# A change to a kernel

A Trainium2 kernel in raw Bass. Each change is traced through the code before it is run; then its result is given, and at the end why.

## The inputs

From the reference program:

~~~python
D_MODEL = 1024
BATCH = 1
SEQ = 1024
DEPTH = 2
DEC_BATCH = 8
DEC_SEQ = 4
PAST_LEN = 8192
PAGE_SIZE = 128
MIX_W = D_MODEL
N_MIXERS = 4
BRANCH_W = MIX_W // N_MIXERS
S5_CH = 16
S5_GROUPS = BRANCH_W // S5_CH
S5_STATE = 64
HGRN_HEADS = 4
HGRN_DK = 64
HGRN_DV = BRANCH_W // HGRN_HEADS
MLSTM_HEADS = 4
MLSTM_DH = BRANCH_W // MLSTM_HEADS
RET_HEADS = 4
RET_DK = 32
RET_DV = BRANCH_W // RET_HEADS
ROPE_BASE = 10000.0
CHUNK = 64
EPS = 1e-6
LOGI_PAD = -1e30
PROJ_SIZES = (
    BRANCH_W, BRANCH_W,
    HGRN_HEADS * HGRN_DK, HGRN_HEADS * HGRN_DK, BRANCH_W, BRANCH_W,
    BRANCH_W, BRANCH_W, BRANCH_W, BRANCH_W, MLSTM_HEADS, MLSTM_HEADS, BRANCH_W,
    RET_HEADS * RET_DK, RET_HEADS * RET_DK, BRANCH_W, BRANCH_W,
)
D_IN = sum(PROJ_SIZES)
kernel_name = 'hymba_style_s5_hgrn2_mlstm_retnet_step'
~~~

The reference program's inputs, by name, type and shape:

~~~text
x_prompt: float32 [1, 1024, 1024]
x_sample: float32 [8, 4, 1024]
state_s5_re: float32 [2, 8, 16, 64]
state_s5_im: float32 [2, 8, 16, 64]
state_hgrn: float32 [2, 8, 4, 64, 64]
state_mlstm_C: float32 [2, 8, 4, 64, 64]
state_mlstm_n: float32 [2, 8, 4, 64]
state_mlstm_m: float32 [2, 8, 4]
state_ret: float32 [2, 8, 4, 32, 64]
norm_w: float32 [2, 1024]
w_in: float32 [2, 1024, 3592]
w_out: float32 [2, 1024, 1024]
final_norm_w: float32 [1024]
s5_lambda_re: float32 [2, 16, 64]
s5_lambda_im: float32 [2, 16, 64]
s5_B_re: float32 [2, 16, 64, 16]
s5_B_im: float32 [2, 16, 64, 16]
s5_C_re: float32 [2, 16, 16, 64]
s5_C_im: float32 [2, 16, 16, 64]
s5_D: float32 [2, 256]
s5_log_dt: float32 [2, 16]
s5_w_glu: float32 [2, 256, 256]
hgrn_lb_logits: float32 [2, 256]
mlstm_b_i: float32 [2, 4]
mlstm_b_f: float32 [2, 4]
~~~

## The kernel

This version passes the check below. Parts that the changes do not touch are left out, as marked.

~~~python
from contextlib import ExitStack
import numpy as np
import concourse.bass as bass
from concourse import mybir
F32 = mybir.dt.float32
F32R = mybir.dt.float32r
U8 = mybir.dt.uint8
ALU = mybir.AluOpType
ACT = mybir.ActivationFunctionType
AX = mybir.AxisListType.X
P = 128
D = 1024
KT = D // P
SEQ, DEPTH, NB, DSEQ = 1024, 2, 8, 4
PAST = 8192
HALF = SEQ // 2
TS = NB * DSEQ
W = HALF + TS
WP = HALF + P
CH = 128
NCH = HALF // CH
WC = 264
D_IN = 3592
EPS = 1e-6
BLOCKS = [
    ("hg_f", 768, 256, "ch", "a"), ("hg_i", 1024, 256, "tok", "a"),
    ("hg_q", 512, 256, "ch", "av"), ("hg_g", 1280, 256, "tok", "av"),
    ("ml_ifg", 2560, 264, "tok", "av"),
    ("ml_q", 1536, 256, "ch", "a"), ("ml_k", 1792, 256, "ch", "a"),
# ... lines 30 to 33 left out
BLOCK = {b[0]: b for b in BLOCKS}
class Signal:
    def __init__(self, nc, ctx, name, keys, unit=1):
        self.sem = ctx.enter_context(nc.semaphore(name))
        self.name, self.unit, self.fired, self.keys = name, unit, set(), list(keys)
        self.value = {k: unit * (i + 1) for i, k in enumerate(self.keys)}
    def inc(self, key):
        assert key in self.value and key not in self.fired, (self.name, key)
        self.fired.add(key)
        return self.sem, self.unit
    def at(self, key):
        return self.sem, self.value[key]
class Chain:
    def __init__(self, nc, ctx, name):
        self.sem, self.n = ctx.enter_context(nc.semaphore(name)), 0
    def inc(self):
        self.n += 1
        return self.sem, 1
    def now(self):
        return self.sem, self.n
class Bank:
    def __init__(self, nc, ctx, name, uses, tensor):
        self.t = tensor
        self.full = Signal(nc, ctx, name + "_full", uses)
        self.free = Signal(nc, ctx, name + "_free", uses)
    def claim(self, pe, key):
        i = self.full.keys.index(key)
        if i:
            pe.wait_ge(*self.free.at(self.full.keys[i - 1]))
def pieces_of_block(n, name):
    odd = n % 2
    kinds = ([(j, m) for j in range(2) for m in range(1 + odd)] if BLOCK[name][3] == "ch"
             else [(t,) for t in [NCH] * odd + list(range(NCH))])
    return [(n, name) + k for k in kinds]
def weave(a, b):
    def groups(steps):
        out = []
        for x in steps:
            if out and (x[0][0] in ("final", "prenorm") or x[1] in ("A0", "AX", "A1", "P", "Q", "N", "u", "store", "e2", "e3", "b", "va", "vb", "wa", "wb") or x[1] is None or isinstance(x[1], tuple) and x[1][0] == "take"):
                out[-1].append(x)
            else:
                out.append([x])
        return out
    a, b = groups(a), groups(b)
    out, i, j = [], 0, 0
    while i < len(a) or j < len(b):
        if j >= len(b) or (i < len(a) and i * len(b) <= j * len(a)):
            out += a[i]
            i += 1
        else:
            out += b[j]
            j += 1
    return out
def spread(a, b):
    at = [i for i, x in enumerate(a) if isinstance(x[1], tuple) and x[1][0] != "take"]
    out = []
    for i, x in enumerate(a):
        out.append(x)
        out += [y for j, y in enumerate(b) if at[j * len(at) // len(b)] == i]
    return out
def long_piece(k):
    return BLOCK[k[1]][3] == "ch" and k[0] % 2 == 0
def make_plan(parts):
    passes = range(2 * DEPTH)
    def project(n, br, after=None):
        out, late = [], []
        for b in BLOCKS:
            if b[0][:2] == br and br in parts:
                ks = pieces_of_block(n, b[0])
                for k in ks:
                    out += [(("proj", n, b[0]), ("mm", k))] + late
                    if long_piece(k):
                        out += [(("proj", n, b[0]), ("mm2", k))]
                    late = [(("proj", n, b[0]), ("take", k))]
                late += (after or {}).get(b[0], [])
        return out + late
    def mix(n, br):
        if br not in parts:
            return []
        cs, out = range(NCH + n % 2), []
        if br == "hg":
            out += [((br, n, 0), x) for x in ("A0", "AX", "A1")]
            for c in cs:
                more = c + 1 in cs
                out += [((br, n, c), "B0")]
                out += [((br, n, c + 1), "A0")] * more
                out += [((br, n, c), "P")]
                out += [((br, n, c + 1), "AX")] * more
                out += [((br, n, c), "Q")]
                out += [((br, n, c - 1), "D")] * (c > 0)
                out += [((br, n, c), "I")] * (c == NCH)
                out += [((br, n, c), "C")]
                out += [((br, n, c + 1), "A1")] * more
                out += [((br, n, c), "N")]
                out += [((br, n, c), "S")] * (c == NCH)
            out += [((br, n, cs[-1]), "D")]
            return out
        for c in cs:
            out.append(((br, n, c), "B0"))
            if c:
                out.append(((br, n, c - 1), "D"))
            out += [((br, n, c), "I")] * (c == NCH)
            out += [((br, n, c), "C"), ((br, n, c), "N")]
            out += [((br, n, c), "S")] * (c == NCH)
        return out + [((br, n, cs[-1]), "D")]
    def norm(n):
        out = []
        for t in range(NCH + n % 2):
            ahead = [t + 1] if n == 0 else [NCH] if t == 1 else []
            out += [(("prenorm", n), u) for u in ([0] if n == t == 0 else []) + ahead if u < NCH + n % 2]
            out.append((("norm", n), t))
        return out
    def with_rows(half, n):
        out, i = [], 0
        for x in half:
            out.append(x)
            if isinstance(x[1], tuple) and x[1][0] != "take":
                if 1 <= i <= NCH:
                    out.append((("prenorm", n), i - 1))
                i += 1
        return out
    def outs(n):
        return [(("out", n), (n, b, t)) for b in range(4) for t in range(NCH + n % 2)]
    def s5set(l):
        return [(("s5set", l), x) for x in ("e", "e2", "e3", "b", "va", "vb", "wa", "wb") + SET_PIECES + ("s",)] if "s5" in parts else []
    def s5(n, stages):
        return [(("s5", n), x) for x in stages] if "s5" in parts else []
    def s5_beside(n):
        todo = project(n + 1, "hg")
        out = s5(n, "w")
        def upto(name, count):
            while todo and count:
                count -= todo[0][1][0] != "take" and todo[0][0][2] == name
                out.append(todo.pop(0))
        upto("hg_f", 4)
        upto("hg_i", 3 if n % 2 == 0 else 4)
        out.append((("hgpre", n + 1), None))
        out.extend(s5(n, "y"))
        upto("hg_q", 1)
        out.extend(s5(n, "s"))
        upto("hg_q", 2)
        out.extend(s5(n, "g"))
        upto("hg_q", 1)
        upto("hg_g", 2)
        return out + s5(n, "z") + todo
    first = norm(0)
    if "s5" in parts:
        first = first[:3] + [(("s5set", 0), "p")] + first[3:] + [(("s5set", 0), "p2"), (("s5set", 0), "p3")]
    head = mix(0, "hg")
    k = head.index((("hg", 0, 0), "B0")) if head else 0
    plan = first + spread(project(0, "hg", {"hg_f": [(("hgpre", 0), None)]}), s5set(0)[:8]) + head[:1] + s5set(0)[8:12] + head[1:k] + s5set(0)[12:]
    head = head[k:]
    filler = []
    for n in passes:
        plan += weave(head, filler + project(n, "ml", {"ml_ifg": [(("mlpre", n), None)]}))
        plan += [(("mlpre", n), "store")] if "ml" in parts else []
        beside = project(n, "rt")
        for t in range(NCH) if n + 1 not in passes and beside else ():
            k = beside.index((("proj", n, "rt_v"), ("mm", (n, "rt_v", t))))
            beside.insert(k + 1, (("final",), t))
        plan += weave(mix(n, "ml"), beside)
        half = project(n, "s5", {"s5_x": s5(n, "u")})
        if n + 1 in passes:
            plan += weave(mix(n, "rt"), with_rows(half, n + 1) + norm(n + 1))
            plan += s5_beside(n)
            head = mix(n + 1, "hg")
            filler, rest = outs(n), s5set(1) if n == 0 else []
            if rest:
                filler = spread(filler[:13], rest[:8]) + filler[13:14] + rest[8:10] + filler[14:15] + rest[10:12] + filler[15:] + rest[12:]
        else:
            done = [(("final",), t) for t in range(2 * NCH + 1)]
            a = [(("last",), (0,) + k) for k in LAST_ORDER]
            m = mix(n, "rt")
            k = m.index((("rt", n, NCH), "I")) if m else 0
            plan += weave(m[:k], half + a[:6])
            plan += s5(n, "w") + a[6:9] + s5(n, ["w2"]) + a[9:12] + s5(n, ["w3"]) + a[12:14] + m[k:k + 1] + s5(n, "y") + a[14:15] + m[k + 1:] + s5(n, "s") + a[15:17]
            plan += s5(n, "g") + a[17:18] + s5(n, "z") + a[18:]
            for t in range(NCH + 1):
                plan += [(("last",), (1, b, t)) for b in range(4)] + done[NCH + t:NCH + t + 1]
    return plan
SET_PIECES = ("t0", "t1", "t2", "t3", "k0", "k1")
LAST_ORDER = [(b, t) for b in (0, 1) for t in range(3)] + [(b, t) for b in (0, 1) for t in (3, 4)] + [(b, t) for b in (2, 3) for t in range(NCH + 1)]
LEVELS = [64, 32, 16, 8, 4, 2, 1]
NL = len(LEVELS)
SLEV = [2, 1]
DLEV = [16, 8, 4, 2, 1]
DB = 32
CONST = {}
def constants():
    p = np.arange(P)[:, None]
    t = np.arange(P)[None, :]
    same = (np.arange(TS)[:, None] // DSEQ == np.arange(TS)[None, :] // DSEQ)
    tri = np.arange(TS)[None, :] >= np.arange(TS)[:, None]
    first = np.ones(W + TS, np.float32)
    first[0:HALF:CH] = 0
    first[HALF::DSEQ] = 0
    parts = {
        "ident": np.eye(P),
        "reset": np.broadcast_to(first, (P, W + TS)),
        "causal": t >= p,
        "cneg": np.where(t >= p, 0.0, -1e30),
        "causal_s": same & tri,
        "cneg_s": np.where(same & tri, 0.0, -1e30),
        "selj": np.stack([(np.arange(4)[:, None] == 2 * j + (np.arange(P) >= 64)[None, :]) for j in range(2)], 1).reshape(4, -1),
        "headsel": np.arange(P)[:, None] // 64 == np.arange(2)[None, :],
        "halfpi": np.full((P, 1), np.pi / 2),
        "gam": (1 - 2.0 ** (-5.0 - p // 32)) ** np.array([[CH, DSEQ]]),
        "bmask": np.arange(TS)[:, None] // DSEQ == np.arange(NB)[None, :],
    }
    at, cols = 0, []
    for k, a in parts.items():
# ... lines 245 to 249 left out
        cols.append(full)
    masks = np.zeros((P, len(DLEV) * 16 + DB), np.float32)
    u = np.arange(16)
    for i, w in enumerate(DLEV):
        masks[:, i * 16:(i + 1) * 16] = (p % DB // (2 * w) == u // w) & (p % (2 * w) < w)
    masks[:, len(DLEV) * 16:] = p % DB == np.arange(DB)
    rot = np.zeros((2, P, 4, W), np.float32)
    inv = (np.float32(10000.0) ** (-np.arange(16, dtype=np.float32) / np.float32(16)))
# ... lines 258 to 268 left out
def trunk_kernel(nc, inp, out, parts=("hg", "ml", "rt", "s5")):
    plan = make_plan(parts)
    ctx = ExitStack()
    with ctx:
        def sb(name, shape, dt=F32):
            return ctx.enter_context(nc.sbuf_tensor(name, shape, dt))
        def signal(name, keys, unit=1):
            return Signal(nc, ctx, name, keys, unit)
        def tiles_of(n):
            return range(NCH + n % 2)
        def chunk_len(c):
            return CH if c < NCH else TS
        def cols(c):
            return slice(c * CH, c * CH + chunk_len(c))
        def outs_of(n):
            return [(n, b, t) for b in range(4) for t in tiles_of(n)]
# ... lines 285 to 289 left out
        in_blocks = [s[1:] for s in steps if s[0] == "proj"]
        pieces = [part[1] for s, part in plan if s[0] == "proj" and part[0] == "mm"]
        out_pieces = [k for s in steps if s[0] == "out" for k in outs_of(s[1])]
        w_loads, proj_uses = [], []
        for s, part in plan:
# ... lines 295 to 306 left out
            elif s[0] == "last":
                if part[0] == 0 and part[1] < 2 and part[2] == 0:
                    w_loads.append((2 * DEPTH - 1, "wo", part[1]))
                proj_uses.append(s + part)
        bank_of = {k: i % 3 for i, k in enumerate(proj_uses)}
        wslot = {k: i % 2 for i, k in enumerate(w_loads)}
        hslot = {k: i % 2 for i, k in enumerate(in_blocks)}
        oslot = {k: i % 3 for i, k in enumerate(out_pieces)}
        last_piece = {b: [k for k in pieces if k[:2] == b][-1] for b in in_blocks}
        mixes = [s for s in steps if s[0] in ("hg", "ml", "rt")]
        pres = [s for s in steps if s[0] in ("hgpre", "mlpre")]
        def decayed_q(c):
            return ex.rearrange("p (a x) -> p a x", a=2) if c < NCH else hq2[:, :, 2 * HALF:2 * W]
        def mix_rows(br, n):
            if br == "hg" and n % 2:
                return [8, 9]
            return {"s5": [0, 1], "hg": [2, 3], "ml": [4, 5], "rt": [6, 7]}[br]
        def mix_order(n):
            return [k for br in ("s5", "hg", "ml", "rt") for k in mix_rows(br, n)]
# ... lines 326 to 361 left out
        psum = ctx.enter_context(nc.psum_tensor("psum", [P, 8, 512], F32))
        PB = [Bank(nc, ctx, f"proj{i}", [k for k in proj_uses if bank_of[k] == i], psum[:, i, :]) for i in range(3)]
# ... lines 364 to 369 left out
        def C(name):
            at, rows, width = CONST[name]
            return const[0:rows, at:at + width]
        ident = C("ident")
        with nc.sbuf_tensor("tail_x", [P, 2 * D], F32) as tail_x:
# ... lines 375 to 378 left out
        with nc.sbuf_tensor("tail_w", [P, 2, KT, WC], F32) as tail_w:
# ... lines 380 to 392 left out
        ST = sb("ST", [P, 4, CH])
# ... lines 394 to 403 left out
        QE = sb("QE", [P, NL, 2, CH])
# ... lines 405 to 411 left out
        class Carve:
            def __init__(self, name, size):
                self.t, self.at, self.size, self.name = sb(name, [P, size]), 0, size, name
            def take(self, *shape, rows=P):
                n = int(np.prod(shape))
                v = self.t[0:rows, self.at:self.at + n]
                self.at += n
                assert self.at <= self.size, (self.name, self.at)
                if len(shape) > 1:
                    names = "abcd"[:len(shape)]
                    v = v.rearrange(f"p ({' '.join(names)}) -> p {' '.join(names)}", **dict(zip(names[1:], shape[1:])))
                return v
        R1, R2 = Carve("r1", 8480), Carve("r2", 10200)
        cm_wide = R1.take(inp["c_masks"].shape[1])
        R1.at = 0
        hq, hk, hcum = R1.take(2 * W), R1.take(2 * W), R1.take(2 * W)
        hv, hgate = R1.take(5, 256), R1.take(5, 256)
        at = R1.at
        E = R1.take(10, 2 * CH)
        R1.at = at
        hf, hu = R1.take(2 * W), R1.take(2 * W)
        R1.at = 0
        rq, rk = R1.take(4, W), R1.take(W)
        rv, rgate = R1.take(5, 256), R1.take(5, 256)
        at = R1.at
        rtab, rtmp = R1.take(4, W), R1.take(2, HALF)
        R1.at = at
# ... lines 439 to 443 left out
        G_, SP_, M_, WK_, A_ = range(5)
        R2.at = 0
# ... lines 446 to 448 left out
        at = R2.at
        ct = [R2.take(8 * 9 * 16) for _ in range(2)]
        R2.at = at
        cWT = R2.take(8, 2, P)
        cK = cW.rearrange("p r q s c -> p (r q s c)")[0:16, :].rearrange("p (g x) -> p g x", g=16)
        R2.at = 0
        ux, U = R2.take(2, W), R2.take(16, 72)
        sG = R2.take(2, 8, 64)
        at = R2.at
        sX, sE = R2.take(2, 8, 65), R2.take(2, 8, 64)
        R2.at = at
        yT = R2.take(2, W)
        R2.at = at + 8 * 65 * 2 + 1024
        sMx = R2.take(16 * P)
        sWT, sT = sMx.rearrange("p (q r x) -> p q r x", q=8, r=2), sMx.rearrange("p (g x) -> p g x", g=16)
        at = R2.at
        sV = R2.take(2, 8, P)
        R2.at = at
        stmp = [R2.take(8, 64) for _ in range(2)]
        R2.at = at
        yg = R2.take(2, W)
        R2.at = at + 2048
# ... lines 471 to 485 left out
        Tm = nc.dram_tensor("Tm", (DEPTH, 16, P, P), F32, kind="Internal").ap()
        WTm = nc.dram_tensor("WTm", (DEPTH, P, 16 * P), F32, kind="Internal").ap()
        VTm = nc.dram_tensor("VTm", (DEPTH, P, 2, 8, P), F32, kind="Internal").ap()
        Em = nc.dram_tensor("Em", (DEPTH, P, 1024), F32, kind="Internal").ap()
        ud = nc.dram_tensor("ud", (256, W), F32, kind="Internal").ap()
        vexp = [QE.rearrange("p l a t -> p (l a t)")[0:TS, 768 + 512 * i:1280 + 512 * i] for i in range(2)]
        gate_of = {"hg": hgate, "rt": rgate, "ml": mgate}
        x1 = nc.dram_tensor("x1", (SEQ + TS, D), F32, kind="Internal").ap()
        x2 = nc.dram_tensor("x2", (SEQ + TS, D), F32, kind="Internal").ap()
        LAST = 2 * DEPTH - 1
# ... lines 496 to 499 left out
        def tail_block(t, b):
            return tail_rows[t][0:chunk_len(t), b // 2, b % 2 * 256:b % 2 * 256 + 256]
        def tail_weights(b):
            if b < 2:
                return wraw[:, wslot[(LAST, "wo", b)], :, 0:256]
            return tail_w[:, hslot[(LAST, ("s5_x", "s5_g")[b - 2])], :, 0:256]
        def x_rows(x, n, t):
            return x[n % 2 * HALF + t * P:n % 2 * HALF + (t + 1) * P, :] if t < NCH else x[SEQ:SEQ + TS, :]
        def x_src(n, t):
            if n >= 2:
                return x_rows(x1, n, t)
            return x_rows(inp["x_prompt"][0], n, t) if t < NCH else inp["x_sample"].rearrange("b s d -> (b s) d")
# ... lines 512 to 529 left out
        wlo_done = signal("wlo_done", [b + (g,) for b in in_blocks for g in range(4)])
        th_keys = [k for k in pieces if BLOCK[k[1]][4] == "av"]
        th_done = signal("th_done", th_keys)
        xo_in = [signal(f"xo_in{s}", [k for k in out_pieces if oslot[k] == s], 16) for s in range(3)]
# ... lines 534 to 594 left out
        def piece_psum(key):
            if BLOCK[key[1]][3] == "ch":
                c0, width = (0, HALF) if key[0] % 2 == 0 else ((0, HALF // 2), (HALF // 2, W - HALF // 2))[key[3]]
                return PB[bank_of[key]].t[:, 0:width], c0, width
            return PB[bank_of[key]].t[:, 0:BLOCK[key[1]][2]], key[2], P if key[2] < NCH else TS
        def tiled(key):
            return BLOCK[key[1]][3] == "tok" and key[2] == NCH
        def columns(key, lo, hi):
            if not tiled(key):
                return [(PB[bank_of[key]].t[:, lo:hi], slice(0, hi - lo))]
            w = BLOCK[key[1]][2] // 4
            cuts = [(g, max(lo, g * w), min(hi, (g + 1) * w)) for g in range(4)]
            return [(PB[bank_of[key]].t[TS * g:TS * g + TS, a - g * w:b - g * w], slice(a - lo, b - lo)) for g, a, b in cuts if a < b]
        def before(keys, key, back=1):
            i = keys.index(key)
            return keys[i - back] if i >= back else None
        def slot_before(k):
            return before([q for q in all_tiles if tslot[q] == tslot[k]], k)
# ... lines 613 to 615 left out
        def split_after(s, part):
            if s[0] == "norm":
                return part == 1 and s[1] == 0
            i = None
            if s[0] == "proj" and part == ("mm", pieces_of_block(*s[1:])[0]):
                i = w_loads.index(s[1:]) + 1
            if s[0] == "out" and part[1:] == (3, 1):
                i = w_loads.index((s[1], "wo", 3)) + 1
            return i is not None and i < len(w_loads) and w_loads[i][1] != "wo"
        def levels(c):
            return LEVELS if c < NCH else SLEV
        def halves(ap, w):
            return ap.rearrange("p (m g w) -> p m g w", g=2, w=w)
        def chunk(buf, c):
            return buf[:, c * 2 * CH:c * 2 * CH + 2 * chunk_len(c)]
        def by_chunk(buf, j, at, ln, rows=slice(0, P)):
            hi = min(at + ln, HALF)
            main = buf[rows, 0:2 * HALF].rearrange("p (c j t) -> p c j t", j=2, t=CH)[:, at // CH:hi // CH, j]
            out = [(main, lambda v: v[:, 0:hi - at].rearrange("p (c t) -> p c t", t=CH))]
            if at + ln > HALF:
                out.append((buf[rows, 2 * HALF + j * TS:2 * HALF + (j + 1) * TS], lambda v: v[:, HALF - at:ln]))
            return out
        ctx.enter_context(nc.allow_non_contiguous_dma(reason="a few small rows of parameters and states"))
        block = ctx.enter_context(nc.Block())
        def weight_columns(k):
            l = k[0] // 2
            if k[1] == "wo":
                return inp["w_out"][l][:, k[2] * 256:(k[2] + 1) * 256], 256
            _, c0, width, _, _ = BLOCK[k[1]]
            return inp["w_in"][l][:, c0:c0 + width], width
        @block.sync
        def _(sp):
# ... lines 648 to 666 left out
            def stored(n):
                for s in range(3):
                    ks = [k for k in out_pieces if k[0] <= n and oslot[k] == s]
                    sp.wait_ge(*xo_out[s].at(ks[-1]))
            def tail_load(t):
                sp.dma_start(tail_rows[t][0:chunk_len(t)], x_src(LAST, t).rearrange("p (a x) -> p a x", a=2)).then_inc(*tail_in[t].inc(t))
            def norm_weights(n):
                src = inp["final_norm_w"] if n == "final" else inp["norm_w"][n // 2]
                sp.dma_start(normw[:, :], src.rearrange("(o d) -> o d", o=1).broadcast_to([P, D])).then_inc(*nw_in.inc(n))
            for l in range(DEPTH):
                sp.dma_start(dt_pairs[8 * l:8 * l + 8], inp["s5_log_dt"][l].rearrange("(a q) -> q a", a=2)).then_inc(*row_in.inc(("dt", l)))
            for i, k in enumerate(("re", "im")):
                for l in range(DEPTH):
                    sp.dma_start(param_rows[8 * l:8 * l + 8, i, :].rearrange("q (a p) -> q a p", a=2),
# ... lines 681 to 693 left out
            def permuted(ap, t):
                a = ap.rearrange("(g c) w -> c g w", c=16)
                return a[:, :, t * 64:(t + 1) * 64] if t < 8 else a[:, :, HALF + (t - 8) * NB:HALF + (t - 7) * NB]
            for s, part in plan:
                if s[0] == "s5set" and part == "e":
                    l = s[1]
                    if l:
                        sp.wait_ge(*s5_dve.at(("s5", 0, "mixed")))
                    for ri, nm in enumerate(("re", "im")):
                        for d in range(2):
                            sp.dma_start(cB[64 * d:64 * d + 64, ri], inp["s5_B_" + nm][l][8 * d:8 * d + 8].rearrange("q p c -> p q c")).then_inc(*set_in.inc(s + (4 * ri + d,)))
# ... lines 705 to 725 left out
                elif s[0] == "s5" and part == "u":
# ... lines 727 to 740 left out
                    sp.dma_start(sMx, WTm[l]).then_inc(*s5_in["W"].inc(s))
                    for k in [k for k in pieces if k[:2] == (n, "s5_x")]:
                        sp.wait_ge(*PB[bank_of[k]].free.at(k))
                    sp.dma_start(ud[:, 0:Wn].rearrange("(j p) w -> p j w", p=P), ux[:, :, 0:Wn]).then_inc(*s5_us.inc(s))
# ... lines 745 to 749 left out
                    if odd:
                        sp.wait_ge(*outb.full.at([m for m in hg_mixes if m[1] == n][-1]))
                        for ri, nm in enumerate(("re", "im")):
                            for d in range(2):
                                sp.dma_start(state_rows[:, 0, ri, 64 * d:64 * d + 64], inp["state_s5_" + nm][l].rearrange("b g p -> (b g) p")).then_inc(*s5_xi.inc(s + (ri, d)))
# ... lines 755 to 763 left out
                elif s[0] == "s5" and part == "s":
                    n, l = s[1], s[1] // 2
                    if n % 2:
                        sp.wait_ge(*s5_rows.at(s))
                        sp.wait_ge(*aux.free.at(s + ("y",)))
                        for ri, nm in enumerate(("re", "im")):
                            for b in range(NB):
                                sp.dma_start(out["d_s5_" + nm][l, b].rearrange("(a q) p -> q a p", a=2),
# ... lines 772 to 817 left out
                elif s in samples and part in ("B0", "D"):
# ... lines 819 to 837 left out
                    if part == "D":
                        sp.wait_ge(*ss_new.at(s))
                    for k, (view, src, dst) in enumerate(moves()):
                        if part == "B0":
                            sp.dma_start(view, src).then_inc(*ss_in.inc(s + (k,)))
# ... lines 843 to 893 left out
        def _(pool):
# ... lines 895 to 899 left out
            def split_low():
                b = blocks.pop(0)
                prev = before(in_blocks, b, 2)
                if prev is not None:
                    pool.wait_ge(*PB[bank_of[last_piece[prev]]].full.at(last_piece[prev]))
                pool.wait_ge(*whi_done.at(b))
                width = BLOCK[b[1]][2]
                for g in range(4):
                    ks = slice(2 * g, 2 * g + 2)
                    nc.gpsimd.tensor_tensor(wlo[:, hslot[b], ks, 0:width], wraw[:, wslot[b], ks, 0:width],
                                            whi[:, hslot[b], ks, 0:width].bitcast(F32), ALU.subtract).then_inc(*wlo_done.inc(b + (g,)))
            def power(k):
                s = tslot[k]
                pool.wait_ge(*ssq_done.at(k))
                if k in final_tiles[NCH:]:
                    nc.gpsimd.tensor_tensor(ssq[:, s:s + 1], ssq[:, s:s + 1], ssq_rest[:, s:s + 1], ALU.add).then_inc(*pool_done.inc())
                    pool.wait_ge(*pool_done.now())
                nc.gpsimd.tensor_scalar(rstd[:, s:s + 1], ssq[:, s:s + 1], 1.0 / D, EPS, ALU.mult, ALU.add).then_inc(*pool_done.inc())
                pool.wait_ge(*pool_done.now())
                nc.gpsimd.tensor_tensor(rstd[:, s:s + 1], rstd[:, s:s + 1], epow[:, 0:1], ALU.pow).then_inc(*rstd_done.inc(k))
            for s, part in plan:
# ... lines 921 to 924 left out
                if s in mixes and part == "N":
                    T = chunk_len(s[2])
# ... lines 927 to 935 left out
        def _(act):
            act.wait_ge(*pool_setup.at("all"))
            blocks = list(in_blocks)
            def split_high():
                b = blocks.pop(0)
                prev = before(in_blocks, b, 2)
                if prev is not None:
                    act.wait_ge(*PB[bank_of[last_piece[prev]]].full.at(last_piece[prev]))
                act.wait_ge(*wr_in[wslot[b]].at(b))
                width = BLOCK[b[1]][2]
                nc.scalar.activation(whi[:, hslot[b], :, 0:width], wraw[:, wslot[b], :, 0:width], ACT.Copy).then_inc(*whi_done.inc(b))
# ... lines 947 to 996 left out
            def take_piece(k):
# ... lines 998 to 1030 left out
                if name == "hg_f":
                    dsts = by_chunk(hf, k[2], at, ln)
                    for i, (dst, of) in enumerate(dsts):
                        nc.scalar.activation(dst, of(ps), ACT.Copy).then_inc(*(done if i == len(dsts) - 1 else act_done.inc()))
                elif name == "ml_q":
                    act.wait_ge(*ml_clear.at(n))
# ... lines 1037 to 1062 left out
            for s, part in plan:
# ... lines 1064 to 1159 left out
                elif s[0] == "hgpre":
# ... lines 1161 to 1164 left out
                    act.wait_ge(*PB[bank_of[lastf]].free.at(lastf))
                    lf2 = [k for k in pieces if k[:2] == (n, "hg_f")]
                    for k in lf2:
                        act.wait_ge(*PB[bank_of[k]].free.at(k))
# ... lines 1169 to 1200 left out
                elif s in mixes and part == "AX":
                    n, c = s[1:]
                    T = chunk_len(c)
# ... lines 1204 to 1209 left out
                    if c == 0:
                        Wn = HALF + TS * (n % 2)
                        for k in [k for k in pieces if k[:2] == (n, "hg_q")]:
                            act.wait_ge(*PB[bank_of[k]].free.at(k))
                        past = [m for m in hg_mixes if m[1] < n]
# ... lines 1215 to 1233 left out
                elif s in mixes and part == "B0":
                    br, n, c = s
                    T = chunk_len(c)
# ... lines 1237 to 1268 left out
                elif s in mixes and part == "D":
                    br, n, c = s
                    T = chunk_len(c)
# ... lines 1272 to 1285 left out
        def _(dve):
            keep_phase = []
            def settle():
                dve.wait_ge(*dve_done.now())
# ... lines 1290 to 1321 left out
            def take_piece(k):
# ... lines 1323 to 1328 left out
                if kind == "av":
                    dve.wait_ge(*th_done.at(k))
                    i = th_keys.index(k) % 2
                    if name == "hg_q":
                        v = th[:, i, 0:ln]
                        dsts = by_chunk(hq, k[2], at, ln)
                        for i, (dst, of) in enumerate(dsts):
                            nc.vector.scalar_tensor_tensor(dst, of(v), 1.0, of(ps), ALU.add, ALU.mult).then_inc(
                                *(bank.free.inc(k) if i == len(dsts) - 1 else dve_done.inc()))
                        return
                    if name == "s5_g":
# ... lines 1340 to 1368 left out
            for s, part in plan:
# ... lines 1370 to 1404 left out
                    def tt(o, a, b, op):
                        nc.vector.tensor_tensor(o, a, b, op).then_inc(*dve_done.inc())
# ... lines 1407 to 1422 left out
                    def ts(o, a, x, y, op0, op1=None):
                        (nc.vector.tensor_scalar(o, a, x, y, op0, op1) if op1 is not None else nc.vector.tensor_scalar(o, a, x, None, op0)).then_inc(*dve_done.inc())
                        settle()
# ... lines 1426 to 1444 left out
                        def less_turns(ph):
                            ts(T2, ph, 1 / (2 * np.pi), 12582912.0, ALU.mult, ALU.add)
                            ts(T2, T2, -12582912.0, None, ALU.add)
                            for piece in (6.28125, 2 * np.pi - 6.28125):
                                nc.vector.scalar_tensor_tensor(ph, T2, -piece, ph, ALU.mult, ALU.add).then_inc(*dve_done.inc())
                                settle()
# ... lines 1451 to 1574 left out
                elif s[0] == "s5" and part in ("w", "w2", "w3"):
                    n, l = s[1], s[1] // 2
                    odd = n % 2
                    def tt(o, a, b, op, inc=None):
                        nc.vector.tensor_tensor(o, a, b, op).then_inc(*(inc or dve_done.inc()))
# ... lines 1580 to 1622 left out
                    if odd:
                        dve.wait_ge(*s5_x0.at(s))
                        dve.wait_ge(*upd.full.at(s + ("w",)))
                        A = [s5c[:, l, i, :].rearrange("p (q o) -> p q o", o=1).broadcast_to([P, 8, NB]) for i in range(2)]
# ... lines 1627 to 1640 left out
                elif s[0] == "s5" and part == "g":
# ... lines 1642 to 1644 left out
                    if n % 2:
                        for j, b in enumerate((aux, upd)):
                            dve.wait_ge(*b.full.at(s + ("t",)))
                            nc.vector.scalar_tensor_tensor(yT[:, j, HALF:W], ux[:, j, HALF:W], s5d[:, l, j:j + 1], b.t[:, 0:TS], ALU.mult, ALU.add).then_inc(
# ... lines 1649 to 1708 left out
                    Wn = W if n % 2 else HALF
                    dve.wait_ge(*pre_act.at(s + (0,)))
                    lf, cum, m, g, a = (rows[:, i, 0:Wn] for i in (SP_, WK_, M_, G_, A_))
                    nc.vector.scalar_tensor_tensor(lf, lf, 0.0, m, ALU.min, ALU.subtract).then_inc(*dve_done.inc())
                    if n % 2 == 0:
                        if n:
                            dve.wait_ge(*ps_out.at([q for q in last_prompt if q[0] == "ml" and q[1] < n][-1] + (7,)))
                            dve.wait_ge(*m_out.at((l - 1, 1)))
                        nc.vector.memset(S_ml[:, :, :], 0.0).then_inc(*dve_done.inc())
                        nc.vector.memset(gb[:, 4:5], 0.0).then_inc(*dve_done.inc())
                    settle()
                    nc.vector.tensor_copy(a, g).then_inc(*dve_done.inc())
                    nc.vector.tensor_tensor_scan(cum, C("reset")[0:4, 0:Wn], lf, 0.0, ALU.mult, ALU.add).then_inc(*dve_done.inc())
                    settle()
                    first = slice(HALF, W, DSEQ)
                    if n % 2:
                        dve.wait_ge(*m_in.at(l))
                        nc.vector.tensor_tensor(rows[:, M_, 0:NB], rows[:, SP_, first], m0[:, :], ALU.add).then_inc(*dve_done.inc())
                        settle()
                        nc.vector.tensor_tensor(rows[:, A_, first], rows[:, M_, 0:NB], rows[:, G_, first], ALU.max).then_inc(*dve_done.inc())
                        nc.vector.memset(rows[:, SP_, first], -1e30).then_inc(*dve_done.inc())
                        settle()
                    nc.vector.tensor_copy(mp[:, 0:1], gb[:, 4:5]).then_inc(*dve_done.inc())
                    nc.vector.tensor_tensor_scan(m, lf, a, gb[:, 4:5], ALU.add, ALU.max).then_inc(*dve_done.inc())
                    settle()
                    nc.vector.tensor_tensor(g, g, cum, ALU.subtract).then_inc(*dve_done.inc())
                    nc.vector.tensor_tensor(a, cum, m, ALU.subtract).then_inc(*dve_done.inc())
                    nc.vector.tensor_copy(mp[:, 1:NCH], rows[:, M_, CH - 1:HALF - 1:CH]).then_inc(*dve_done.inc())
                    nc.vector.tensor_copy(gb[:, 4:5], rows[:, M_, HALF - 1:HALF]).then_inc(*dve_done.inc())
                    settle()
                    def per_chunk(slot, lo, hi, w):
                        return rows[:, slot, lo:hi].rearrange("p (c w) -> p c w", w=w)
                    for lo, hi, w, prev in ((0, HALF, CH, mp), (HALF, W, DSEQ, m0))[:1 + n % 2]:
                        k = (hi - lo) // w
                        nc.vector.tensor_tensor(per_chunk(SP_, lo, hi, w), per_chunk(A_, lo, hi, w),
                                                prev[:, :].rearrange("p (c o) -> p c o", o=1).broadcast_to([4, k, w]), ALU.add).then_inc(*dve_done.inc())
                        nc.vector.tensor_tensor(per_chunk(WK_, lo, hi, w), per_chunk(G_, lo, hi, w),
                                                per_chunk(A_, lo, hi, w)[:, :, w - 1:w].broadcast_to([4, k, w]), ALU.add).then_inc(*dve_done.inc())
                    settle()
                    nc.vector.memset(small[0:4, 62:63], 0.0).then_inc(*pre_dve.inc(s + (0,)))
                elif s in mixes and part == "A0":
                    n, c = s[1:]
                    T, cc = chunk_len(c), cols(c)
                    if c:
                        dve.wait_ge(*scores.full.at(("hg", n, c - 1, 0)))
                    for i, w in [*enumerate(levels(c)), (7, None)]:
                        blk, at = (2 * w, w) if w else ((CH if c < NCH else DSEQ),) * 2
                        x, e = (v.rearrange("p (m w) -> p m w", w=blk) for v in (chunk(hcum, c), E[:, i, 0:2 * T]))
                        nc.vector.tensor_tensor(e, x, x[:, :, at - 1:at].broadcast_to([P, 2 * T // blk, blk]), ALU.subtract).then_inc(
                            *(dve_done.inc() if w else hg_diff.inc(s)))
                    nc.vector.tensor_tensor(E[:, 9, 0:2 * T], chunk(hq, c), chunk(hk, c), ALU.mult).then_inc(*dve_done.inc())
                elif s in mixes and part == "A1":
                    n, c = s[1:]
                    T, cc = chunk_len(c), cols(c)
                    nb, L = (1, CH) if c < NCH else (NB, DSEQ)
                    prev = before(mixes, s)
                    settle()
                    dve.wait_ge(*hg_exp.at(s))
                    nc.vector.tensor_copy(hdec[:, c % 2, :, 0:nb], E[:, 8, 0:2 * T].rearrange("p (j t) -> p j t", j=2)[:, :, L - 1:T:L]).then_inc(*dve_done.inc())
                    for i, w in enumerate(levels(c)):
                        ks = [halves(v, w)[:, :, 0] for v in (E[:, i, 0:2 * T], chunk(hk, c))]
                        nc.vector.tensor_tensor(ks[0], ks[0], ks[1], ALU.mult).then_inc(*dve_done.inc())
                    nc.vector.tensor_tensor(E[:, 7, 0:2 * T], E[:, 7, 0:2 * T], chunk(hk, c), ALU.mult).then_inc(*dve_done.inc())
                    dve.wait_ge(*hg_pad.at(n))
                    if c == 0 and ("s5", n - 1, 1, "p") in s5_out.value:
                        dve.wait_ge(*s5_out.at(("s5", n - 1, 1, "p")))
                    q2 = hq2[:, :, c * 2 * CH:c * 2 * CH + 2 * T]
                    for i, w in enumerate(levels(c)):
                        e2 = E[:, i, 0:2 * T].rearrange("p (o m g w) -> p o m g w", o=1, g=2, w=w)[:, :, :, 1].broadcast_to([P, 2, T // w, w])
                        nc.vector.tensor_tensor(QE[:, i, :, 0:T].rearrange("p a (m w) -> p a m w", w=w), e2,
                                                q2.rearrange("p a (m g w) -> p a m g w", g=2, w=w)[:, :, :, 1], ALU.mult).then_inc(*dve_done.inc())
                    settle()
                    nc.vector.memset(small[0:1, 61:62], 0.0).then_inc(*hg_prod.inc(s))
                    if prev:
                        dve.wait_ge(*outb.full.at(prev))
                    nc.vector.tensor_tensor(decayed_q(c), E[:, 8, 0:2 * T].rearrange("p (o x) -> p o x", o=1).broadcast_to([P, 2, 2 * T]),
                                            q2, ALU.mult).then_inc(*hg_qd.inc(s))
                elif s in hg_mixes and part == "P":
                    c = s[2]
                    T = chunk_len(c)
                    past = [m for m in hg_st.keys if hg_mixes.index(m) < hg_mixes.index(s)]
                    dt = D32 if c < NCH else STs
                    if c < NCH and past:
                        dve.wait_ge(*hg_st.at(past[-1]))
                    if c == NCH:
                        dve.wait_ge(*outb.full.at(before(mixes, s)))
                    dve.wait_ge(*scores.full.at(s + (0,)))
                    ls = DLEV if c < NCH else SLEV
                    for i, w in enumerate(ls):
                        if i:
                            settle()
                        if i == len(ls) - 1 and c < NCH:
                            dve.wait_ge(*hg_evac.at(s))
                        m = DLEV.index(w) * 16
                        o = dt[0:T, :, 0:DB].rearrange("p h (n g w) -> p h n g w", g=2, w=w)[:, :, :, 1]
                        mask = cm[0:T, m:m + 16].rearrange("p (o n w) -> p o n w", o=1, w=w).broadcast_to([T, 4, 16 // w, w])
                        dat = scores.t[0:T, 1, i * 64:(i + 1) * 64].rearrange("p (h n w) -> p h n w", h=4, w=w)
                        nc.vector.copy_predicated(o, mask, dat).then_inc(*(scores.free.inc(s + (0,)) if i == len(ls) - 1 else dve_done.inc()))
                    dve.wait_ge(*scores.free.at(s + (0,)))
                    dve.wait_ge(*aux.free.at(s + ("turn",)))
                    settle()
                    m = len(DLEV) * 16
                    nc.vector.copy_predicated(dt[0:T, :, 0:DB], cm[0:T, m:m + DB].rearrange("p (o t) -> p o t", o=1).broadcast_to([T, 4, DB]),
                                              small[0:T, 0:4].rearrange("p (h o) -> p h o", o=1).broadcast_to([T, 4, DB])).then_inc(*hg_pred.inc(s))
                elif s in mixes and part == "B0" and s[0] != "hg":
                    br, n, c = s
                    T = chunk_len(c)
# ... lines 1816 to 1836 left out
                elif s in mixes and part in ("I", "S"):
# ... lines 1838 to 1840 left out
                    def expand(h):
                        vs = (v_all[0:TS, c, h * 64:h * 64 + 64] if v_all is not None else mvv[0:TS, c, h, 0:64])
                        nc.vector.tensor_tensor(vexp[h % 2].rearrange("p (b v) -> p b v", b=NB),
                                                vs.rearrange("p (o v) -> p o v", o=1).broadcast_to([TS, NB, 64]),
                                                C("bmask").rearrange("p (b o) -> p b o", o=1).broadcast_to([TS, NB, 64]), ALU.mult).then_inc(*vexp_done.inc(s + (h,)))
                    if part == "I":
                        for k in [k for k in pieces if k[:2] == (n, {"hg": "hg_i", "rt": "rt_v", "ml": "ml_v"}[br])]:
                            dve.wait_ge(*PB[bank_of[k]].free.at(k))
                        if br == "hg":
# ... lines 1850 to 1875 left out
                elif s in mixes and part == "N":
# ... lines 1877 to 1920 left out
                    if nb == 1:
# ... lines 1922 to 1926 left out
                        else:
                            S = S_hg if br == "hg" else S_ml
# ... lines 1929 to 1968 left out
        def _(pe):
            pe.wait_ge(*const_in.at("packed"))
            pe.wait_ge(*dt_rows.at("wide"))
            for k, (rows_, at_) in enumerate(((16, 0), (16, 16), (16, 32), (4, 48), (4, 52))):
                mm = nc.tensor.transpose(aux.t[:, at_:at_ + rows_], param_rows[0:rows_, k, :], ident[0:rows_, 0:rows_])
            mm.then_inc(*aux.full.inc(("params", -1)))
            pe.wait_ge(*pool_setup.at("all"))
            for s, part in plan:
# ... lines 1977 to 1988 left out
                elif s[0] == "proj" and part[0] in ("mm", "mm2"):
# ... lines 1990 to 1992 left out
                    for k in [part[1]]:
                        bank = PB[bank_of[k]]
                        if part[0] == "mm":
                            bank.claim(pe, k)
                        if part[0] == "mm" and k == [q for q in pieces if q[:2] == b][0]:
                            for t in tiles_of(n):
                                for g in range(2):
# ... lines 2000 to 2031 left out
                elif s[0] == "s5set" and part in SET_PIECES:
                    i = int(part[1])
                    banks = [PB[bank_of[s + (part, a)]] for a in range(1 + (part[0] == "k"))]
                    pe.wait_ge(*set_dve.at(s + ("W",)))
                    for a, bank in enumerate(banks):
                        bank.claim(pe, s + (part, a))
                    if part[0] == "t":
# ... lines 2039 to 2041 left out
                    else:
                        for q in range(4):
                            for ri in range(2):
                                for a, bank in enumerate(banks):
                                    h = slice(64 * a, 64 * a + 64)
                                    mm = nc.tensor.matmul(bank.t[0:16, q * P:(q + 1) * P], cBb[h, ri, 4 * i + q, :],
# ... lines 2048 to 2078 left out
                    def both_halves(out, T_cols, b0, X):
                        for q in range(8):
                            for a in range(2):
                                nc.tensor.matmul(out(q, a), U[:, 8 * a + q, b0], sT[:, 8 * a + q, T_cols], start=True, stop=False)
                            for ri in range(2):
                                for a in range(2):
                                    h = slice(64 * a, 64 * a + 64)
                                    v = slice(0, T_cols.stop - T_cols.start)
                                    yield nc.tensor.matmul(out(q, a), X(h, ri, q), sV[h, ri, q, v], start=False, stop=ri == 1)
# ... lines 2088 to 2101 left out
                    def turned(out, rows_, nb, steps_):
                        for a in range(2):
                            for t in range(steps_):
                                yield nc.tensor.transpose(out(a, t), rows_[64 * a:64 * a + nb, t * P:(t + 1) * P], ident[64 * a:64 * a + nb, 64 * a:64 * a + nb])
# ... lines 2106 to 2131 left out
                elif s[0] == "mlpre" and part is None:
                    n = s[1]
                    scores.claim(pe, s + (0,))
                    for k in [k for k in pieces if k[:2] == (n, "ml_ifg")]:
                        pe.wait_ge(*PB[bank_of[k]].free.at(k))
                    for t in range(NCH):
# ... lines 2138 to 2145 left out
                elif s in mixes and part in ("B0", "I", "C", "S"):
# ... lines 2147 to 2151 left out
                    def v(h):
                        if br == "ml":
                            return mvv[0:T, c, h, :]
                        return (hv if br == "hg" else rv)[0:T, c, h * 64:h * 64 + 64]
                    def q(h):
                        if br == "hg":
                            return decayed_q(c)[:, h % 2, h // 2 * T:h // 2 * T + T]
                        return (rq if br == "rt" else mq)[:, h, cc]
                    def state(h, b=None):
                        j = 0 if br == "rt" else h // 2
                        if b is not None:
                            return sst[:, j, b, 0:dv]
                        return S_rt[:, :] if br == "rt" else (S_hg if br == "hg" else S_ml)[:, j, :]
                    def score_bank(j):
                        scores.claim(pe, s + (j,))
                        if br == "hg":
                            pe.wait_ge(*hg_prod.at(s))
                            def score(o, i, k0, kn, q0, qn):
                                return nc.tensor.matmul(o.rearrange("p (a x) -> p a x", a=2), E[:, i, k0:k0 + kn], QE[:, i, :, q0:q0 + qn], start=True, stop=True)
                            top = 2 if c < NCH else 0
                            for jj in range(2):
                                if top:
                                    score(scores.t[0:64, 0, jj * 128:jj * 128 + 128], 0, jj * T, 64, jj * 64, 64)
                                    for b in range(2):
                                        score(scores.t[64 * b:64 * b + 32, 0, 256 + jj * 64:320 + jj * 64], 1, jj * T + 64 * b, 32, jj * 64 + 32 * b, 32)
                                for i in range(top, len(levels(c))):
                                    for g in range(T // DB):
                                        mm = score(scores.t[DB * g:DB * g + DB, 1, (i - top) * 64 + jj * 32:(i - top) * 64 + jj * 32 + 32], i,
# ... lines 2180 to 2191 left out
                    if part == "B0":
# ... lines 2193 to 2198 left out
                        if c in (0, NCH):
                            for k in [k for k in pieces if k[0] == n and k[1] in ("hg_i", "rt_v", "ml_v", "ml_k", "ml_q") and k[1][:2] == br]:
                                pe.wait_ge(*PB[bank_of[k]].free.at(k))
                        aux.claim(pe, tk)
# ... lines 2203 to 2211 left out
                        if br == "ml":
                            for i, slot in enumerate((G_, SP_, M_, WK_)):
                                nc.tensor.transpose(aux.t[0:T, 256 + 4 * i:260 + 4 * i], rows[:, slot, cc], ident[0:4, 0:4])
                            nb = NB if sample else 1
# ... lines 2216 to 2291 left out
                elif s in mixes and part == "D":
                    br, n, c = s
                    T = chunk_len(c)
# ... lines 2295 to 2319 left out
                elif s[0] == "out":
# ... lines 2321 to 2332 left out
                    r = chunk_len(k[2])
                    for kt, row in enumerate(mix_order(n)):
                        if r == TS:
                            for g in range(4):
# ... lines 2337 to 2342 left out
OUTPUTS = {
# ... lines 2344 to 2351 left out
def kernel(**inputs):
    import concourse.bacc as bacc
    from concourse.bass_utils import run_bass_kernel_spmd
    nc = bacc.Bacc("TRN2", target_bir_lowering=False, num_devices=1, dynamic_dma_scratch_size=1024)
    packed, masks, rot = constants()
    arrays = {"c_packed": packed, "c_masks": masks, "c_rot": rot}
    arrays.update({k: np.ascontiguousarray(v) for k, v in inputs.items()})
    inp = {k: nc.dram_tensor("in_" + k, a.shape, mybir.dt.from_np(a.dtype), kind="ExternalInput").ap() for k, a in arrays.items()}
    out = {k: nc.dram_tensor("out_" + k, shape, F32, kind="ExternalOutput").ap() for k, shape in OUTPUTS.items()}
    trunk_kernel(nc, inp, out)
    r = run_bass_kernel_spmd(nc, [{"in_" + k: a for k, a in arrays.items()}], core_ids=[0])
    return tuple(r.results[0]["out_" + k] for k in OUTPUTS)
~~~

## The check

Each version is built for the chip and then run in the instruction-level simulator with its race detector on. The run must end, and the outputs must be finite and agree with the reference within bounds. A version can fail by a data race, a semaphore race, a deadlock, NaN or inf, wrong values, a read of memory that it has not written, or a refusal by the build. The simulator fills memory that was never written with NaN and refuses most reads of bytes that still belong to an earlier tile.

## Change 1, to the kernel above

~~~diff
--- before.py
+++ after.py
@@ -175,7 +175,10 @@
         out.extend(s5(n, "g"))
         upto("hg_q", 1)
         upto("hg_g", 2)
-        return out + s5(n, "z") + todo
+        ahead = mix(n + 1, "hg")[:3]
+        i = [j for j, x in enumerate(todo) if x[1][0] == "mm"]
+        i = i[1] if len(i) > 1 else len(todo)
+        return out + ahead[:1] + s5(n, "z") + ahead[1:2] + todo[:i] + ahead[2:] + todo[i:]
     first = norm(0)
     if "s5" in parts:
         first = first[:3] + [(("s5set", 0), "p")] + first[3:] + [(("s5set", 0), "p2"), (("s5set", 0), "p3")]
@@ -196,7 +199,7 @@
         if n + 1 in passes:
             plan += weave(mix(n, "rt"), with_rows(half, n + 1) + norm(n + 1))
             plan += s5_beside(n)
-            head = mix(n + 1, "hg")
+            head = mix(n + 1, "hg")[3:]
             filler, rest = outs(n), s5set(1) if n == 0 else []
             if rest:
                 filler = spread(filler[:13], rest[:8]) + filler[13:14] + rest[8:10] + filler[14:15] + rest[10:12] + filler[15:] + rest[12:]
@@ -1751,6 +1754,9 @@
                     T, cc = chunk_len(c), cols(c)
                     if c:
                         dve.wait_ge(*scores.full.at(("hg", n, c - 1, 0)))
+                    else:
+                        for k in [k for k in pieces if k[:2] == (n, "hg_q")]:
+                            dve.wait_ge(*PB[bank_of[k]].free.at(k))
                     for i, w in [*enumerate(levels(c)), (7, None)]:
                         blk, at = (2 * w, w) if w else ((CH if c < NCH else DSEQ),) * 2
                         x, e = (v.rearrange("p (m w) -> p m w", w=blk) for v in (chunk(hcum, c), E[:, i, 0:2 * T]))
~~~

### Trace

1. Hunks, in order.
 - `s5_beside`: the end of the list becomes `A0`, `z`, `AX`, `todo[:i]`, `A1`, `todo[i:]`, for chunk 0 of `hg` in pass n+1. It touches, among others, `E`, `QE`, `hq`, `hk`, `hcum`, and the semaphores `hg_diff`, `hg_exp`, `hg_prod`, `hg_qd`, `hg_pad`.
 - `make_plan`: `head` becomes `mix(n + 1, "hg")[3:]`.
 - DVE `A0`: for c = 0 it waits on `free` of every `hg_q` piece.

2. Are steps lost or doubled? `mix` starts with `A0`, `AX`, `A1` of chunk 0. The first three go to `s5_beside(n)` for n = 0, 1, 2, and `[3:]` starts at `B0`. Pass 0 keeps its own cut at `head[k:]`. Each step therefore appears once, so `assert key in self.value and key not in self.fired` is not provoked by a duplicate.

3. Could `A0` wait on a free that DVE posts only later? DVE itself posts `bank.free.inc(k)` for `hg_q`. Odd n+1 has four `hg_q` pieces without `mm2`; even n+1 has two, each with `mm` and `mm2`, again four counted steps. The calls with 1 + 2 + 1 consume them. The last `hg_q` take is still pending. `upto("hg_g", 2)` then pops `mm g0`, the pending `take` of `hg_q`, and `mm g1`. The last take thus precedes `A0` for both parities. Pass 0 puts `A0` after the whole projection. That closes the deadlock question.

4. The cut in `todo`. It is `take g0, mm g2, take g1, mm g3, ...`; the first two `mm` indices are 1 and 3, so i = 3. `A1` falls after `take g1`. The relative order of all projection pieces and of `z` is unchanged, so `proj_uses`, `bank_of` and the parity of `th` stay as they were. No other mix lies between the old and new places, so the order of `mixes` and `before(mixes, s)` stay too. Line 285 on, which forms `steps`, is left out.

5. Who writes what `A0` reads? `hq` comes from DVE's takes; the new wait covers each last write. The Trainium skill ("VectorE: DVE Perf Modes") says the drain alone does not make a same-engine read after write safe, so this wait is needed. For a split take, the earlier destination increments `dve_done`, and the awaited `free` belongs to a later instruction of the strict FIFO queue. `hcum` and `hk` come from `hgpre`, which stands before every `hg_q` take. If ACT writes one of them, each `hg_q` take waits `th_done.at(k)`, posted by ACT after its `hgpre` work. The body of `hgpre` is mostly left out.

6. Does `A0` overwrite live bytes? In `R1`, 3 x 1088 + 2 x 1280 = 5824 is the start of `E`, which ends at 8384. `hf` and `hu` occupy 5824 to 8000. Their ACT and DVE readers in `hgpre` precede the `hg_q` takes by the chain of step 5. The bytes 8000 to 8384 lie in `rtmp` (7456 to 8480), used by pass n's `rt`. PE's `hg_q` matmuls follow the `rt` work in PE order, and the takes wait on them. `hgate` ends at 5824, so pending `hg_g` takes do not meet `E`.

7. `A0` before `z`: do they share memory? The printed s5 views `ux`, `U`, `yT`, `yg`, `sX` are in `R2`; `E`, `hq`, `hk`, `hcum` are in `R1`. The `z` code is left out. No printed line of s5 names `R1`.

8. `AX` on ACT. It comes after `z` and after DVE's `A0`; for c = 0 it already waits on all `hg_q` frees. The padding into `hq2` and its wait on earlier mixes are left out; the list `past` is printed. Could it reach bytes still read for s5? It keeps its place behind `z` on ACT and overtakes only `hg_g` takes.

9. `A1` on DVE. `settle()` and `hg_exp.at(s)` cover `E`. Before `QE` it waits `hg_pad.at(n)` and, where the key exists, `s5_out.at(("s5", n - 1, 1, "p"))`. SP handles part `s` before `z`, so the printed stage order gives no cycle, although the exact increment is left out. `decayed_q` is written only after `outb.full.at(prev)`, and `prev` is the last `rt` mix, complete in the plan before `s5_beside`. `hg_prod` still precedes PE's `B0`.

10. The weave. The head now starts with `[B0, A0, P, AX, Q]` instead of the group `[A0, AX, A1]`. This is the shape pass 0 already has. `A0` of chunk 1 waits `scores.full.at(("hg", n, c - 1, 0))`, which comes from PE's `B0` in front of it. PE's `B0` waits on `hg_i` frees, whose takes came before. Filler `out` steps now start after `B0`, which needs none of them.

11. Weighing. No deadlock, lost step or uncovered read follows from the printed lines. The riskiest new access is `A0` reading `hq` and overwriting `hf` and `hu` before `z` has settled anything; `dve.wait_ge(*PB[bank_of[k]].free.at(k))`, together with `th_done`, closes it. The remaining risk lies in the left-out `z`, `hgpre` and `AX` lines. The forecast is a pass.

Verdict before the run: it passes the check (chance of passing: 82 in 100).

### Result

The version passed the check.

## Why change 1 passed

A near version deadlocked:

~~~text
DeadlockException: Deadlock detected!
simulate(): machine quiescent with 14 timeline(s) still parked — deadlock:
  Core 0: DVE waits for ACT, ACT waits for DVE.
  Core 0: DVE is stuck at I-4828 (TensorScalarPtr, kernel.py:1338): th_done (Sem143) is 17 and must be >= 18. ACT I-2008 (Activation, kernel.py:1030) would add 1, but comes 5 instructions after I-2002, where ACT is stuck; 60 more instructions would add to it.
  Core 0: ACT is stuck at I-2002 (EventSemaphore, just before kernel.py:1221): proj0_free (Sem101) is 26 and must be >= 27. DVE I-4829 (TensorScalarPtr, kernel.p
~~~

From that version to this one:

~~~diff
--- before.py
+++ after.py
@@ -174,9 +174,10 @@
         upto("hg_q", 2)
         out.extend(s5(n, "g"))
-        ahead = mix(n + 1, "hg")[:3]
-        out.extend(ahead[:2])
         upto("hg_q", 1)
         upto("hg_g", 2)
-        return out + ahead[2:] + s5(n, "z") + todo
+        ahead = mix(n + 1, "hg")[:3]
+        i = [j for j, x in enumerate(todo) if x[1][0] == "mm"]
+        i = i[1] if len(i) > 1 else len(todo)
+        return out + ahead[:1] + s5(n, "z") + ahead[1:2] + todo[:i] + ahead[2:] + todo[i:]
     first = norm(0)
     if "s5" in parts:
@@ -1754,4 +1755,7 @@
                     if c:
                         dve.wait_ge(*scores.full.at(("hg", n, c - 1, 0)))
+                    else:
+                        for k in [k for k in pieces if k[:2] == (n, "hg_q")]:
+                            dve.wait_ge(*PB[bank_of[k]].free.at(k))
                     for i, w in [*enumerate(levels(c)), (7, None)]:
                         blk, at = (2 * w, w) if w else ((CH if c < NCH else DSEQ),) * 2
~~~

The change could most easily break in the position of `AX` relative to the `hg_q` takes. On ACT, `AX` for c = 0 runs `act.wait_ge(*PB[bank_of[k]].free.at(k))` for every `hg_q` piece. DVE posts those frees in `take_piece`, after `dve.wait_ge(*th_done.at(k))`, and ACT posts `th_done` in its own take. Every `hg_q` take must therefore precede `AX` in ACT's stream.

The near version put `out.extend(ahead[:2])` before `upto("hg_q", 1)`. In an odd pass three of the four takes were then still ahead. The message shows the cycle. ACT is stuck at I-2002 on `proj0_free` at 26, needing 27. DVE is stuck at I-4828 on `th_done` at 17, needing 18. The supplying I-2008 lies behind I-2002. I-4829 is likely the second write of a piece that crosses `HALF`, the one with `bank.free.inc(k)`.

Here `upto("hg_q", 1)` and `upto("hg_g", 2)` run first. The second pops `mm` of g1 only after the last `hg_q` take, and `return out + ahead[:1] + s5(n, "z") + ahead[1:2]` places `AX` later still.

The rule comes from the code and the message: a wait must not precede, on its own queue, an instruction on which its increment depends. The new `A0` wait orders its reads of `hq`; a version without it was not run in this order.

On a chip. No chip run of this version is shown, and a pass in the simulator leaves that open.

The trace in hindsight. The forecast was right. Step 3 decided it by showing that the last `hg_q` take precedes `A0`. It asked only about DVE, and step 8 noted the ACT waits at `AX` without tracing the ACT to DVE to ACT cycle that the near version met; step 3's order closes it.

Step 3 is false for odd passes at "pops `mm g0`, the pending `take` of `hg_q`, and `mm g1`": four entries are popped, take q2, mm g0, take q3, mm g1. The conclusion stands.

Steps 5 to 9 rest partly on left-out `hgpre`, `z` and `AX` lines. The pass settles those doubts for the simulator only.

To carry over. When a step is hoisted past entries of a delayed-take plan, list the takes still pending for each parity, and check every engine's waits in that step against increments that depend on its own later takes.
